# A change to a kernel

A Trainium2 kernel in raw Bass. Each change is traced through the code before it is run; then its result is given, and at the end why.

## The inputs

From the reference program:

~~~python
D_MODEL = 1024
BATCH = 1
SEQ = 1024
DEPTH = 2
DEC_BATCH = 8
DEC_SEQ = 4
PAST_LEN = 2048
PAGE_SIZE = 128
N_MIXERS = 4
GROUP_W = D_MODEL // N_MIXERS
HEAD_DIM = 64
N_HEADS = GROUP_W // HEAD_DIM
CONV_W = 3
DIL_PAIRS = ((128, 1), (512, 4), (2048, 16))
DIL_BLOCK = 128
MAX_WINDOW = 2048
DSA_TOPK = 256
DSA_QBLOCK = 128
IDX_HEADS = 4
IDX_DIM = 32
CHUNK = 128
GMLP_GROUPS = 4
ROPE_THETA = 500000.0
ROPE_FRAC = 4
D_FF = -(-8 * D_MODEL // (3 * 256)) * 256
EPS = 1e-6
SPLIT_SIZES = (GROUP_W,) * 9 + (IDX_HEADS * IDX_DIM, IDX_DIM, IDX_HEADS) + (GROUP_W,) * 2
PROJ_COLS = sum(SPLIT_SIZES)
ATTN_SCALE = HEAD_DIM ** -0.5
kernel_name = "hymba_conv_dilated_dsa_gmlp_step"
_drawn_inputs = setup_inputs
def setup_inputs(seed: int = 0) -> dict:
    key = jax.random.key(seed)
    ks = jax.random.split(key, 24)
    n_pages = PAST_LEN // PAGE_SIZE
    n_pool = (5 * DEC_BATCH * n_pages) // 4
    wb = min(MAX_WINDOW, PAST_LEN)
    def nrm(k, shape, s=1.0):
        return s * jax.random.normal(k, shape, jnp.float32)
    perm = jax.random.permutation(ks[8], n_pool)
    page_table = perm[:DEC_BATCH * n_pages].reshape(DEC_BATCH, n_pages).astype(jnp.int32)
    return {
        "x_prompt": nrm(ks[0], (BATCH, SEQ, D_MODEL)),
        "x_sample": nrm(ks[1], (DEC_BATCH, DEC_SEQ, D_MODEL)),
        "cache_conv_a": nrm(ks[2], (DEPTH, DEC_BATCH, CONV_W - 1, GROUP_W)),
        "cache_k_b": nrm(ks[3], (DEPTH, DEC_BATCH, wb, N_HEADS, HEAD_DIM)),
        "cache_v_b": nrm(ks[4], (DEPTH, DEC_BATCH, wb, N_HEADS, HEAD_DIM)),
        "cache_k_c": nrm(ks[5], (DEPTH, n_pool, PAGE_SIZE, N_HEADS, HEAD_DIM)),
        "cache_v_c": nrm(ks[6], (DEPTH, n_pool, PAGE_SIZE, N_HEADS, HEAD_DIM)),
        "cache_kidx_c": nrm(ks[7], (DEPTH, n_pool, PAGE_SIZE, IDX_DIM)),
        "page_table": page_table,
        "w_in": nrm(ks[9], (DEPTH, D_MODEL, PROJ_COLS), D_MODEL ** -0.5),
        "conv_w_a": nrm(ks[10], (DEPTH, CONV_W, GROUP_W), 0.5),
        "ln_g_d": 1.0 + nrm(ks[11], (DEPTH, GROUP_W), 0.05),
        "ln_b_d": nrm(ks[12], (DEPTH, GROUP_W), 0.02),
        "w_s_d": nrm(ks[13], (DEPTH, GMLP_GROUPS, CHUNK, CHUNK), CHUNK ** -0.5),
        "b_s_d": 1.0 + nrm(ks[14], (DEPTH, GMLP_GROUPS, CHUNK), 0.1),
        "w_o": nrm(ks[15], (DEPTH, D_MODEL, D_MODEL), D_MODEL ** -0.5),
        "w_gate": nrm(ks[16], (DEPTH, D_MODEL, D_FF), D_MODEL ** -0.5),
        "w_up": nrm(ks[17], (DEPTH, D_MODEL, D_FF), D_MODEL ** -0.5),
        "w_down": nrm(ks[18], (DEPTH, D_FF, D_MODEL), D_FF ** -0.5),
        "g_pre_mix": 1.0 + nrm(ks[19], (DEPTH, D_MODEL), 0.05),
        "g_post_mix": 1.0 + nrm(ks[20], (DEPTH, D_MODEL), 0.05),
        "g_pre_ffn": 1.0 + nrm(ks[21], (DEPTH, D_MODEL), 0.05),
        "g_post_ffn": 1.0 + nrm(ks[22], (DEPTH, D_MODEL), 0.05),
    }
def setup_inputs(seed=0):
    import zlib
    import numpy as np
    out = dict(_drawn_inputs(seed))
    spreads = {}
    factors = {'ln_b_d': 2.872}
    for name, (base, spread) in spreads.items():
        noise = np.random.default_rng([zlib.crc32(name.encode()), seed]).standard_normal(out[name].shape)
        drawn = base * np.exp(spread * noise) if base else spread * noise
        out[name] = __import__('jax').numpy.asarray(drawn.astype(out[name].dtype))
    for name, factor in factors.items():
        out[name] = (out[name] * factor).astype(out[name].dtype)
    return out
~~~

## The kernel

This version passes the check below. Parts that the changes do not touch are left out, as marked.

~~~python
from contextlib import ExitStack, contextmanager
import numpy as np
import concourse.bass as bass
from concourse import mybir
ALU = mybir.AluOpType
ACT = mybir.ActivationFunctionType
AX = mybir.AxisListType
F32 = mybir.dt.float32
BF16 = mybir.dt.bfloat16
I32 = mybir.dt.int32
F32R = mybir.dt.float32r
P = 128
D = 1024
DEPTH = 2
SEQ = 1024
DB, DT = 8, 4
PAST = 2048
PAGE = 128
PAGES = PAST // PAGE
POOL_PAGES = 5 * DB * PAGES // 4
GW = 256
NH, HD = 4, 64
IXH, IXD = 4, 32
TOPK = 256
FF = 2816
EPS = 1e-6
SCALE = HD ** -0.5
THETA = 500000.0
NEG = -1e30
TAKEN = -3e38
SQ = PAST // 4
SLOTS = [7, 6, 2, "s", 5, 4, 3]
KC = D // P
FC = FF // P
NS = DB * DT
TILES = SEQ // P + 1
PT = SEQ // P
# ... lines 38 to 46 left out
FAR_TILES = (PAST - 512) // 16 * DT // P
NEAR_TILES = 512 // P
BT = FAR_TILES + NEAR_TILES
CT = PAGES
# ... lines 51 to 59 left out
def constants():
# ... lines 61 to 73 left out
    own = hb[:, None] == b[None, :]
# ... lines 75 to 100 left out
    for name, half in (("rope_h", HD // 8), ("rope_i", IXD // 8)):
        inv = np.float32(THETA) ** (-np.arange(half, dtype=np.float32) / np.float32(half))
# ... lines 103 to 118 left out
        def sb(name, shape, dt=F32, stack=es):
            return stack.enter_context(nc.sbuf_tensor(name, shape, dt))
# ... lines 121 to 132 left out
        c.sb = sb
        c.ps = es.enter_context(nc.psum_tensor("ps", [P, NBANK, 512], F32))
        c.xpark = nc.dram_tensor("xpark", (P, KC * T), F32, kind="Internal").ap()
        c.ident = sb("ident", [P, P])
# ... lines 137 to 140 left out
        c.tables = sb("tables", [1, DB * PAGES], I32)
# ... lines 142 to 175 left out
def load_x(c, sem, st):
# ... lines 177 to 182 left out
    ps = c.ps
    with nc.Block() as block:
        @block.sync
        def _(sp):
# ... lines 187 to 190 left out
            for n in range(TILES):
# ... lines 192 to 194 left out
                src = io["x_prompt"][0, n * P:n * P + m, :] if n < PT else io["x_sample"].rearrange("b t d -> (b t) d")
# ... lines 196 to 222 left out
def store_y(c, sem, st):
# ... lines 224 to 228 left out
    ps = c.ps
    with nc.Block() as block:
        @block.sync
        def _(sp):
            for n in range(TILES):
                m = tok(n)
                sp.wait_ge(copied, 2 * (n + 1))
                dst = io["y_prompt"][0, n * P:n * P + m, :] if n < PT else io["y_sample"].rearrange("b t d -> (b t) d")
# ... lines 237 to 264 left out
    nc, io, ps, xT = c.nc, c.io, c.ps, c.xT
    sb = lambda n, shape: c.sb(f"a_{n}", shape, stack=st)
    g, sq, acc, rstd = sb("g", [P, KC]), sb("sq", [P, 2, T]), sb("acc", [P, T]), sb("rstd", [P, T])
    s = lambda n: c.layer_sem(f"a_{n}")
    g_in, parked, squared, added, summed, rooted, inverted, h_done = (
        s(n) for n in ("g_in", "parked", "squared", "added", "summed", "rooted", "inverted", "h_done"))
# ... lines 271 to 302 left out
    def sb(name, shape, dt=F32):
        return c.sb(name, shape, dt, stack=st)
    c.kT = {"b": c.xT[:, 0:2, :], "c": c.xT[:, 2:4, :]}
# ... lines 306 to 312 left out
    c.mask_c = sb("mask_c", [P, P * PT * (PT + 1) // 2], BF16)
    c.mask_s = sb("mask_s", [P, SQ + NS])
    c.vn = sb("vn", [P, TILES, GW])
    c.ext_p = sb("ext_p", [P, 2, SEQ + 2])
# ... lines 317 to 319 left out
def projections(c, st):
    nc, io, ps, hT, l = c.nc, c.io, c.ps, c.hT, c.l
    sb = lambda name, shape: c.sb(name, shape, stack=st)
# ... lines 323 to 340 left out
    TG = 4
    width = [sum(w for _, w in g) for g in groups]
    loads, at = [], [0, 0]
    for g, parts in enumerate(groups):
        at[g % 2] += 16 * len(parts)
        loads.append(at[g % 2])
    items = [(g, n) for g in range(TG) for n in range(TILES)]
# ... lines 348 to 362 left out
    with nc.Block() as block:
# ... lines 364 to 391 left out
        def _(pe):
            def turn(t):
# ... lines 394 to 429 left out
        def _(act):
# ... lines 431 to 445 left out
            for q in range(8):
                act.wait_ge(proj_done, NI + q + 1)
                i = NI + 3 * q
                for th in range(3):
                    a, b = th * TH, (th + 1) * TH
                    src = ps[:, (i + th) % 6, :]
# ... lines 452 to 457 left out
                    else:
                        dst = [None, None, c.mT[:, 0], c.mT[:, 1], c.acT[:, 0], c.acT[:, 1], c.mT[:, 6], c.mT[:, 7]][q]
# ... lines 460 to 532 left out
def conv_and_gate(c, st):
    nc, io, ps, l = c.nc, c.io, c.ps, c.l
    sb = lambda name, shape: c.sb(name, shape, stack=st)
# ... lines 536 to 551 left out
    with nc.Block() as block:
# ... lines 553 to 596 left out
        def _(dve):
# ... lines 598 to 610 left out
            nt = 0
# ... lines 612 to 638 left out
            for n in range(TILES):
                m = tok(n)
                dve.wait_ge(gated, n + 1)
                for k in range(2):
                    src, dst = ps[:, 4 + n % 2, k * P:k * P + m], gate_p[:, n % 2, k, 0:m]
                    b = bs[:, k, :]
                    if n == PT:
                        src, dst = (x.rearrange("p (b t) -> p b t", b=DB) for x in (src, dst))
# ... lines 647 to 652 left out
            dve.tensor_copy(state_t[:, :], ps[:NST, 3, 0:GW]).then_inc(state_copied, 1)
def select_keys(c, st):
    nc, io, ps, l = c.nc, c.io, c.ps, c.l
    sb = lambda name, shape, dt=F32: c.sb(name, shape, dt, stack=st)
    flat, used = c.hT[:, :, :].rearrange("p k t -> p (k t)"), [0]
    def of_h(*dims):
        a = used[0]
        used[0] += int(np.prod(dims))
        assert used[0] <= KC * T
        names = "abc"[:len(dims)]
        return flat[:, a:used[0]].rearrange(f"p ({' '.join(names)}) -> p {' '.join(names)}", **dict(zip(names, dims)))
    score = {n: of_h((n + 1) * P) for n in range(PT)[TOPK // P:]}
    score["s"] = sb("score_s", [P, SQ + NS])
    own, ixz = of_h(DB, P), of_h(DB, P)
# ... lines 667 to 670 left out
    room = relu[:, :, :, :].rearrange("p a b t -> p (a b t)").rearrange("p (a t) -> p a t", a=4)
    rep_heads, sum_quarter, new_ok = sb("rep_heads", [NS, P]), sb("sum_quarter", [P, 4, P]), sb("new_ok", [P, NS])
    same, before = sb("same_row", [P, P]), sb("before_row", [P, P])
# ... lines 674 to 677 left out
    slots = by_dve + by_act[0] + by_act[1]
# ... lines 679 to 696 left out
    items = [(n, a, min(512, (n + 1) * P - a)) for n in range(TOPK // P, PT) for a in range(0, (n + 1) * P, 512)]
# ... lines 698 to 700 left out
    with nc.Block() as block:
        @block.sync
        def _(sp):
            for dst, name in ((causal[:, :], "causal"), (own[:, :, :].rearrange("p b t -> p (b t)"), "own_col"), (rep_heads[:, :], "rep_heads"),
# ... lines 705 to 707 left out
                sp.dma_start(dst, io[name]).then_inc(in_, 16)
            for ch in range(HC):
                if ch >= 2:
                    sp.wait_ge(q["ki_turned"], 2 * (ch - 1))
                for b in range(DB):
                    for p_ in range(4):
                        i = b * PAGES + 4 * ch + p_
                        page = sp.value_load(c.tables[0:1, i:i + 1], min_val=0, max_val=POOL_PAGES - 1)
                        sp.dma_start(ki_in[32 * p_:32 * p_ + 32, ch % 2, b, :], page_keys[page]).then_inc(ki_sem[ch % 2], 16)
        @block.tensor
        def _(pe):
# ... lines 719 to 725 left out
            pe.wait_ge(relud, len(items))
# ... lines 727 to 731 left out
            pe.matmul(ps[:, 1, 0:IXH], rep_heads[:, :], c.wi[:NS, PT, :], start=True, stop=True).then_inc(q["w_up"], 1)
# ... lines 733 to 761 left out
        def _(act):
# ... lines 763 to 769 left out
            for i in range(2 * HC):
# ... lines 771 to 773 left out
                act.activation(ki_t[:, 4 * (i % 2):4 * (i % 2) + 4, :].rearrange("p b t -> p (b t)"), ps[:, 2, :], ACT.Copy).then_inc(q["ki_copied"], 1)
# ... lines 775 to 783 left out
            for j, x in enumerate(slots):
                N = SQ + NS if x == "s" else (x + 1) * P
                act.wait_ge(q["sel"], j + 1)
                dst = c.mask_s[:, :] if x == "s" else c.mask_c[:, mask_at(x)]
                act.activation(dst, room[:, 2 + j % 2, 0:N], ACT.Copy, bias=NEG, scale=-NEG).then_inc(q["mask"], 1)
        @block.vector
        def _(dve):
# ... lines 791 to 800 left out
            dve.tensor_copy(qi4[:, :, :, :], c.qi_tok[:, :].rearrange("p (h d) -> p h d", h=IXH).unsqueeze(2).to_broadcast([NS, 4, 4, IXD])).then_inc(q["qi4"], 1)
# ... lines 802 to 824 left out
            dve.tensor_tensor(ixz[:, :, :], ixf[:, :].unsqueeze(1).to_broadcast([P, DB, P]), own[:, :, :], ALU.mult).then_inc(q["ixz"], 1)
# ... lines 826 to 911 left out
            for j, x in enumerate(slots):
                X = score[x][:, :]
                N = X.shape[-1]
                above, equal, rank = room[:, 0, 0:N], room[:, 1, 0:N], room[:, 2 + j % 2, 0:N]
                step(dve.tensor_scalar(X, X, sign[:, at[x]], None, ALU.mult))
                if x == "s":
                    dve.tensor_scalar(above, X, kth[:, at[x]], None, ALU.is_gt, ALU.add, accum_out=part[:, :]).then_inc(q["part"], 1)
                    dve.wait_ge(q["part"], BITS + 3)
                    sum_quarters(count[:, at[x]])
                    dve.tensor_scalar(equal, X, kth[:, at[x]], None, ALU.is_equal, ALU.add, accum_out=part[:, :]).then_inc(q["part"], 1)
# ... lines 922 to 927 left out
                step(dve.tensor_scalar(rank_max[:, at[x]], count[:, at[x]], -1.0, TOPK + 0.5, ALU.mult, ALU.add))
                if j >= 2:
                    dve.wait_ge(q["mask"], j - 1)
                step(dve.tensor_tensor_scan(rank, equal, equal, 0.0, ALU.add, ALU.max))
# ... lines 932 to 934 left out
def attend_prompt(c, st):
    nc, io, ps = c.nc, c.io, c.ps
    sb = lambda name, shape, dt=F32: c.sb(name, shape, dt, stack=st)
    bias_b = sb("bias_b", [P, SEQ])
    S = sb("scores", [P, 2, SEQ])
    PTs = sb("probs_t", [P, 2, PT, P])
    O = sb("out_tok", [P, 2, GW])
    mx, sm, rs = sb("row_max", [P, 2]), sb("row_sum", [P, 2]), sb("row_inv", [P, 2])
    s = c.layer_sem
    in_, scored, biased, maxed, exped, turned, unloaded, pv_done, inv_done, out_done, o_turned, o_copied, s_freed = (
        s(f"at_{n}") for n in ("in", "scored", "biased", "maxed", "exped", "turned", "unloaded", "pv", "inv", "out", "o_turned", "o_copied", "s_freed"))
    jobs = [(x, n, h) for x in "bc" for n in range(PT) for h in range(NH)]
    batches = [(j, a, min(4, n + 1 - a)) for j, (x, n, h) in enumerate(jobs) for a in range(0, n + 1, 4)]
    of_job = [[b for b, (jj, _, _) in enumerate(batches) if jj == j] for j in range(len(jobs))]
    J = len(jobs)
    with nc.Block() as block:
# ... lines 951 to 954 left out
        def _(pe):
            def score(j):
# ... lines 957 to 960 left out
                N = (n + 1) * P
                for a in range(0, N, 512):
                    w = min(512, N - a)
                    ins = pe.matmul(ps[:, 2 * (j % 2) + a // 512, 0:w], c.mT[r:r + 64, c.chunk[x] + h // 2, cols(n)],
                                    c.kT[x][r:r + 64, h // 2, a:a + w], start=True, stop=True)
                ins.then_inc(scored, 1)
            def turn(j):
                pe.wait_ge(exped, j + 1)
                for b in of_job[j]:
                    _, a, nb = batches[b]
                    if b >= 2:
                        pe.wait_ge(unloaded, b - 1)
                    for q in range(nb):
                        ins = pe.transpose(ps[:, 4 + b % 2, q * P:(q + 1) * P], S[:, j % 2, (a + q) * P:(a + q + 1) * P], c.ident[:, :])
                    ins.then_inc(turned, 1)
            def values(j):
                x, n, h = jobs[j]
                pe.wait_ge(unloaded, of_job[j][-1] + 1)
                if j >= 1:
                    pe.wait_ge(out_done, j)
                for q in range(n + 1):
                    ins = pe.matmul(ps[:, 6, h * HD:(h + 1) * HD], PTs[:, j % 2, q, :], c.v[x][:, q, h * HD:(h + 1) * HD],
                                    start=(q == 0), stop=(q == n))
                ins.then_inc(pv_done, 1)
            def turn_out(t):
# ... lines 986 to 988 left out
                for k in range(2):
                    ins = pe.transpose(ps[:, 7, k * P:(k + 1) * P], O[:, t % 2, k * P:(k + 1) * P], c.ident[:, :])
                ins.then_inc(o_turned, 1)
            for j in range(J + 2):
                if j < J:
                    score(j)
                if 1 <= j <= J:
                    turn(j - 1)
                if j >= 2:
                    values(j - 2)
# ... lines 999 to 1002 left out
        def _(act):
            def unload(j):
                for b in of_job[j]:
                    _, a, nb = batches[b]
# ... lines 1007 to 1009 left out
                    act.activation(PTs[:, j % 2, a:a + nb, :].rearrange("p b t -> p (b t)"), ps[:, 4 + b % 2, 0:nb * P], ACT.Copy).then_inc(unloaded, 1)
            for j in range(J + 1):
                if j < J:
# ... lines 1013 to 1016 left out
                    act.activation(S[:, j % 2, 0:(n + 1) * P], S[:, j % 2, 0:(n + 1) * P], ACT.Exp, bias=mx[:, j % 2:j % 2 + 1],
                                   accum_out=sm[:, j % 2:j % 2 + 1]).then_inc(exped, 1)
# ... lines 1019 to 1021 left out
        def _(dve):
            def norm_out(j):
                x, n, h = jobs[j]
                dve.wait_ge(exped, j + 1)
                dve.reciprocal(rs[:, j % 2:j % 2 + 1], sm[:, j % 2:j % 2 + 1]).then_inc(inv_done, 1)
# ... lines 1027 to 1030 left out
                dve.tensor_scalar(O[:, (j // NH) % 2, h * HD:(h + 1) * HD], ps[:, 6, h * HD:(h + 1) * HD], rs[:, j % 2:j % 2 + 1],
                                  None, ALU.mult).then_inc(out_done, 1)
            def copy_out(t):
                x, n, _ = jobs[t * NH]
                dve.wait_ge(o_turned, t + 1)
                dve.tensor_copy(c.mT[:, c.chunk[x]:c.chunk[x] + 2, cols(n)],
                                ps[:, 7, 0:GW].rearrange("p (k t) -> p k t", k=2)).then_inc(o_copied, 1)
            dve.wait_ge(in_, 16)
            for j in range(J + 2):
                if j < J:
                    x, n, h = jobs[j]
                    N = (n + 1) * P
                    dve.wait_ge(scored, j + 1)
                    if j >= 2:
                        dve.wait_ge(turned, of_job[j - 2][-1] + 1)
                    bias = bias_b[:, SEQ - N:SEQ] if x == "b" else c.mask_c[:, mask_at(n)]
                    dve.scalar_tensor_tensor(out=S[:, j % 2, 0:N], in0=ps[:, 2 * (j % 2):2 * (j % 2) + 2, :].rearrange("p b t -> p (b t)")[:, 0:N],
                                             scalar=SCALE, in1=bias, op0=ALU.mult, op1=ALU.add).then_inc(biased, 1)
                    dve.wait_ge(biased, j + 1)
                    dve.tensor_reduce(mx[:, j % 2:j % 2 + 1], S[:, j % 2, 0:N], AX.X, ALU.max, negate=True).then_inc(maxed, 1)
                if j >= 2:
                    norm_out(j - 2)
                    if (j - 2) % NH == 1 and j - 2 > NH:
                        copy_out((j - 2) // NH - 1)
            copy_out(J // NH - 1)
def attend_sample(c, st):
    nc, io, ps, l = c.nc, c.io, c.ps, c.l
    sb = lambda name, shape, dt=F32: c.sb(name, shape, dt, stack=st)
    flat, used = c.hT[:, :, :].rearrange("p k t -> p (k t)"), [0]
    def of_h(*dims):
        a = used[0]
        used[0] += int(np.prod(dims))
# ... lines 1063 to 1293 stand in the diff
    def __init__(self, c, st, name, blocks, raw, hi, lo):
        self.blocks, self.raw, self.hi, self.lo = blocks, raw, hi, lo
        s = lambda n: c.layer_sem(f"{name}_{n}")
        self.loaded = [s(f"w_loaded{i}") for i in range(2)]
        self.hi_done, self.lo_done, self.used = s("w_hi"), s("w_lo"), s("w_used")
    def load(self, sp, j):
        src = self.blocks[j]
        if j >= 2:
            sp.wait_ge(self.lo_done, j - 1)
        sp.dma_start(self.raw[:, j % 2, 0:src.shape[1], :], src).then_inc(self.loaded[j % 2], 16)
    def split_hi(self, act, j):
        K = self.blocks[j].shape[1]
        act.wait_ge(self.loaded[j % 2], 16 * (j // 2 + 1))
        if j >= 2:
            act.wait_ge(self.used, j - 1)
        act.activation(self.hi[:, j % 2, 0:K, :], self.raw[:, j % 2, 0:K, :], ACT.Copy).then_inc(self.hi_done, 1)
    def split_lo(self, pool, j):
        K = self.blocks[j].shape[1]
        pool.wait_ge(self.hi_done, j + 1)
        pool.tensor_tensor(self.lo[:, j % 2, 0:K, :], self.raw[:, j % 2, 0:K, :], self.hi[:, j % 2, 0:K, :].bitcast(F32),
                           ALU.subtract).then_inc(self.lo_done, 1)
    def multiply(self, pe, j, out, x_hi, x_lo, before_chunk=None):
        K = self.blocks[j].shape[1]
        pe.wait_ge(self.lo_done, j + 1)
        for k in range(K):
            if before_chunk:
                before_chunk(k)
            for i, (w, x) in enumerate(((self.hi, x_hi), (self.hi, x_lo), (self.lo, x_hi))):
# ... lines 1322 to 1325 left out
def mix_out(c, st):
    nc, io, ps, l, xT, mT = c.nc, c.io, c.ps, c.l, c.xT, c.mT
    sb = lambda n, shape, dt=F32: c.sb(f"wo_{n}", shape, dt, stack=st)
# ... lines 1329 to 1333 left out
    x_in, g_in, m_hi, m_lo, copied, squared, added, summed, rooted, inverted, scaled, x_done, x_sq, x_add, h_raw, h_hi, h_lo, parked = (
        s(n) for n in ("x_in", "g_in", "m_hi", "m_lo", "copied", "squared", "added", "summed", "rooted", "inverted", "scaled",
                       "x_done", "x_sq", "x_add", "h_raw", "h_hi", "h_lo", "parked"))
    banks = lambda d: ps[:, 3 * (d % 2):3 * (d % 2) + 3, 0:TH]
    with nc.Block() as block:
# ... lines 1339 to 1351 left out
        def _(pe):
# ... lines 1353 to 1356 left out
            for r, total in enumerate((added, x_add)):
# ... lines 1358 to 1366 left out
        def _(act):
            W.split_hi(act, 0)
            for k in range(KC):
                act.activation(c.act_hi[:, k, :], mT[:, k, :], ACT.Copy).then_inc(m_hi, 1)
# ... lines 1371 to 1377 left out
            for r in range(2):
                act.wait_ge(summed, r + 1)
                act.activation(by3(rstd[:, :]), ps[:, 0:3, 0:TH], ACT.Sqrt, bias=c.eps[:, 0:1], scale=1.0 / D).then_inc(rooted, 1)
                for k in range(KC):
# ... lines 1382 to 1386 left out
                    else:
                        act.wait_ge(h_raw, k + 1)
                        act.activation(c.act_hi[:, k, :], mT[:, k, :], ACT.Copy).then_inc(h_hi, 1)
# ... lines 1390 to 1399 left out
        def _(dve):
# ... lines 1401 to 1409 left out
            dve.reciprocal(rstd[:, :], rstd[:, :]).then_inc(inverted, 1)
# ... lines 1411 to 1413 left out
            for k in range(KC):
# ... lines 1415 to 1417 left out
                dve.tensor_tensor(xT[:, k, :], xT[:, k, :], mT[:, k, :], ALU.add).then_inc(x_done, 1)
            dve.wait_ge(rooted, 2)
            dve.reciprocal(rstd[:, :], rstd[:, :]).then_inc(inverted, 1)
# ... lines 1421 to 1429 left out
def add_squares(pool, acc, sq, k, squared, added):
# ... lines 1431 to 1433 left out
    pool.tensor_tensor(acc[:, :], acc[:, :], sq[:, k % 2, :], ALU.add).then_inc(added, 1)
def ffn(c, st):
    nc, io, ps, l = c.nc, c.io, c.ps, c.l
    fT = c.xT
    PART = KC
    parts = [list(range(a, min(a + PART, FC))) for a in range(0, FC, PART)]
# ... lines 1440 to 1462 left out
    with nc.Block() as block:
# ... lines 1464 to 1468 left out
        def _(pe):
            for j, (kind, p_, i) in enumerate(kinds):
                if j >= 2 and j % 2 == 0:
                    pe.wait_ge(freed[0], j // 2)
                elif j >= 2:
                    prev = kinds[j - 2]
                    if prev[0] == "up":
                        pe.wait_ge(mul_done, sum(len(x) for x in parts[:prev[1]]) + prev[2] + 1)
# ... lines 1477 to 1502 left out
        def _(dve):
            n = 0
            for j, (kind, p_, i) in enumerate(kinds):
# ... lines 1506 to 1520 left out
                else:
                    dve.tensor_tensor(by3(fT[:, i, :]), banks(j), by3(fT[:, i, :]), ALU.add).then_inc(freed[j % 2], 1)
def ffn_norm(c, st):
    nc, io, ps, l, xT = c.nc, c.io, c.ps, c.l, c.xT
    sb = lambda n, shape: c.sb(f"fn_{n}", shape, stack=st)
# ... lines 1526 to 1529 left out
    with nc.Block() as block:
# ... lines 1531 to 1541 left out
        def _(act):
# ... lines 1543 to 1547 left out
            act.activation(by3(rstd[:, :]), ps[:, 0:3, 0:TH], ACT.Sqrt, bias=c.eps[:, 0:1], scale=1.0 / D).then_inc(rooted, 1)
        @block.vector
        def _(dve):
# ... lines 1551 to 1553 left out
            dve.reciprocal(rstd[:, :], rstd[:, :]).then_inc(inverted, 1)
            dve.wait_ge(inverted, 1)
            dve.wait_ge(x_in, 32)
            for k in range(KC):
                dve.scalar_tensor_tensor(out=xT[:, k, :], in0=xT[:, k, :], scalar=g[:, k:k + 1], in1=rstd[:, :],
                                         op0=ALU.mult, op1=ALU.mult).then_inc(scaled, 1)
                if k:
                    dve.wait_ge(scaled, k)
                    dve.tensor_tensor(xT[:, k - 1, :], xT[:, k - 1, :], xin[:, k - 1, :], ALU.add).then_inc(x_done, 1)
            dve.wait_ge(scaled, KC)
            dve.tensor_tensor(xT[:, KC - 1, :], xT[:, KC - 1, :], xin[:, KC - 1, :], ALU.add).then_inc(x_done, 1)
# ... lines 1565 to 1573 left out
def build(nc, shapes):
    io = {n: nc.dram_tensor(f"in_{n}", sh, dt, kind="ExternalInput").ap() for n, (sh, dt) in shapes.items()}
    for n, sh in _OUTS:
        io[n] = nc.dram_tensor(f"out_{n}", sh, F32, kind="ExternalOutput").ap()
# ... lines 1578 to 1587 left out
~~~

## The check

Each version is built for the chip and then run in the instruction-level simulator with its race detector on. The run must end, and the outputs must be finite and agree with the reference within bounds. A version can fail by a data race, a semaphore race, a deadlock, NaN or inf, wrong values, a read of memory that it has not written, or a refusal by the build. The simulator fills memory that was never written with NaN and refuses most reads of bytes that still belong to an earlier tile.

## Change 1, to the kernel above

~~~diff
--- before.py
+++ after.py
@@ -1063,231 +1063,264 @@
         assert used[0] <= KC * T
         names = "abc"[:len(dims)]
         return flat[:, a:used[0]].rearrange(f"p ({' '.join(names)}) -> p {' '.join(names)}", **dict(zip(names, dims)))
+    tiles = {"b": BT, "c": CT}
     own = of_h(DB, P)
+    qz = {x: of_h(2, DB, P) for x in "bc"}
+    S = {x: of_h(tiles[x] * P + NS) for x in "bc"}
+    qf = {x: sb(f"q_rows_{x}", [P, 2, P]) for x in "bc"}
     rep_quarter = sb("rep_quarter", [P, 4, P])
     bias_sb = sb("bias_sb", [P, BT * P + NS])
-    qf = sb("q_rows", [P, 2, P])
-    qz = of_h(2, DB, P)
-    kin = sb("k_in", [P, 3, 4, GW])
+    KSLOTS, VSLOTS = 4, 4
+    kin = sb("k_in", [P, KSLOTS, 4, GW])
     kt = c.acT.rearrange("p k t -> p (k t)")[:, 0:2048].rearrange("p (i a t) -> p i a t", i=2, a=2)
-    S = of_h(PAST + NS)
-    PTs = sb("probs_s_t", [P, PAGES + 1, P])
+    PTs = {x: sb(f"probs_s_t_{x}", [P, tiles[x] + 1, P]) for x in "bc"}
     VP = 8
-    vin = sb("v_in", [P, 2, VP, GW])
-    mx, sm, rs = sb("max_s", [P, 1]), sb("sum_s", [P, 1]), sb("inv_s", [P, 1])
+    rooms = [sb("v_in", [P, VP * GW])[:, :], c.vn[:, 0:VP, :].rearrange("p t n -> p (t n)"),
+             c.ext_p[:, :, :].rearrange("p k t -> p (k t)")[:, 0:VP * GW], c.mask_c[:, 0:2 * VP * GW].bitcast(F32)]
+    vin = [room.rearrange("p (t n) -> p t n", t=VP) for room in rooms]
+    mx, sm, rs = ({x: sb(f"{n}_{x}", [P, 1]) for x in "bc"} for n in ("max_s", "sum_s", "inv_s"))
     s = c.layer_sem
-    names = ("const", "qf", "qz", "k_turned", "k_copied",
+    names = ("const", "qf", "qz", "k_turned", "k0_copied", "k1_copied",
              "qk", "masked", "new_keys", "s_copied", "max", "exp", "inv", "norm", "p_turned", "p_copied", "pv", "out")
     q = {n: s(f"sm_{n}") for n in names}
-    k_sem = [s(f"sm_k_in{i}") for i in range(3)]
-    v_sem = [s(f"sm_v_in{i}") for i in range(2)]
+    k_sem = [[s(f"sm_k_in{u}_{i}") for i in range(KSLOTS)] for u in range(2)]
+    v_sem = [[s(f"sm_v_in{u}_{i}") for i in range(VSLOTS)] for u in range(2)]
     scol = slice(SEQ, T)
     pool = {"k": io["cache_k_c"][l].rearrange("g s h d -> g s (h d)"), "v": io["cache_v_c"][l].rearrange("g s h d -> g s (h d)")}
     win = {"k": io["cache_k_b"][l].rearrange("b s h d -> b s (h d)"), "v": io["cache_v_b"][l].rearrange("b s h d -> b s (h d)")}
-    chunks = {"b": [(0, 4), (4, BT - 4)], "c": [(4 * i, 4) for i in range(CT // 4)]}
-    kitems = [(x, ci, a, nt, b) for x in "cb" for ci, (a, nt) in enumerate(chunks[x]) for b in range(DB)]
-    vitems = {"c": [(b, a, VP) for b in range(DB) for a in range(0, CT, VP)], "b": [(b, 0, BT) for b in range(DB)]}
-    vall = [("c", *v) for v in vitems["c"]] + [("b", *v) for v in vitems["b"]]
-    def window_tile(dst, which, b, t):
-        if t < FAR_TILES:
+    chunks = {"b": [(0, FAR_TILES), (FAR_TILES, NEAR_TILES)], "c": [(4 * i, 4) for i in range(CT // 4)]}
+    kitems = [(x, ci, a, nt, b) for x in "bc" for ci, (a, nt) in enumerate(chunks[x]) for b in range(DB)]
+    NKB = len(chunks["b"]) * DB
+    vitems = [("b", b, 0, BT) for b in range(DB)] + [("c", b, a, VP) for b in range(DB) for a in range(0, CT, VP)]
+    NVB = DB
+    values_after = {NKB + 8 + 3 * j: j for j in range(NVB)}
+    assert max(values_after) < len(kitems)
+    TURN_AT = NKB + 7
+    EXP_AT = NKB
+    def parts(which, x, b, a, nt, dst):
+        if x == "c":
+            return [(b * PAGES + a + t, dst[:, t, :], pool[which]) for t in range(nt)]
+        out = []
+        for t in range(a, min(a + nt, FAR_TILES)):
             src = win[which][b, t * 16 * (P // DT):(t + 1) * 16 * (P // DT), :].rearrange("(g r) n -> g r n", r=16)[:, 0:DT, :]
-            return dst, src
-        a = PAST - 512 + (t - FAR_TILES) * P
-        return dst, win[which][b, a:a + P, :]
-    kat, vat = [], []
-    cnt = [0] * 3
-    for i, (x, ci, a, nt, b) in enumerate(kitems):
-        cnt[i % 3] += 16 * nt
-        kat.append(cnt[i % 3])
-    cnt = [0] * 2
-    for i, (x, b, a, nt) in enumerate(vall):
-        cnt[i % 2] += 16 * nt
-        vat.append(cnt[i % 2])
-    VOFF = len(vitems["c"])
+            out.append((None, dst[:, t - a, :], src))
+        if a + nt > FAR_TILES:
+            src = win[which][b, PAST - 512:PAST, :].rearrange("(t p) n -> p t n", p=P)
+            out.append((None, dst[:, FAR_TILES - a:BT - a, :], src))
+        return out
+    k_parts = [parts("k", x, b, a, nt, kin[:, i % KSLOTS]) for i, (x, ci, a, nt, b) in enumerate(kitems)]
+    v_parts = [parts("v", x, b, a, nt, vin[i % VSLOTS]) for i, (x, b, a, nt) in enumerate(vitems)]
+    def wait_loads(pe, parts_of, sems, slots, i):
+        for u in range(2):
+            n = sum(len(parts_of[j][u::2]) for j in range(i % slots, i + 1, slots))
+            pe.wait_ge(sems[u][i % slots], 16 * n)
+    pgroups = [(x, a, min(4, tiles[x] - a)) for x in "bc" for a in range(0, tiles[x], 4)]
+    pgroups = [g for g in pgroups if g[0] == "b"] + [("b", BT, 0)] + [g for g in pgroups if g[0] == "c"] + [("c", CT, 0)]
+    NGB = sum(1 for g in pgroups if g[0] == "b")
+    def fetch(eng, transfers, done):
+        for place, dst, src in transfers:
+            if place is not None:
+                src = src[eng.value_load(c.tables[0:1, place:place + 1], min_val=0, max_val=POOL_PAGES - 1)]
+            eng.dma_start(dst, src).then_inc(done, 16)
+    ask_v = {NKB + 3 * j: j for j in range(VSLOTS)}
+    ask_v.update({i + 1: VSLOTS + j for i, j in values_after.items()})
+    def load_k(eng, turn, i):
+        if i >= KSLOTS:
+            eng.wait_ge(q["k_turned"], 2 * (i - KSLOTS + 1))
+        fetch(eng, k_parts[i][turn::2], k_sem[turn][i % KSLOTS])
+    def load_v(eng, turn, i):
+        if i >= VSLOTS:
+            eng.wait_ge(q["pv"], i - VSLOTS + 1)
+        fetch(eng, v_parts[i][turn::2], v_sem[turn][i % VSLOTS])
+    def load_step(eng, turn, i):
+        if i + KSLOTS < len(kitems):
+            load_k(eng, turn, i + KSLOTS)
+        if i in ask_v:
+            load_v(eng, turn, ask_v[i])
+    def load_rest(eng, turn):
+        for j in range(max(v for i, v in ask_v.items() if i < len(kitems)) + 1, len(vitems)):
+            load_v(eng, turn, j)
     with nc.Block() as block:
         @block.sync
         def _(sp):
             for dst, name in ((own[:, :, :].rearrange("p b t -> p (b t)"), "own_col"), (rep_quarter[:, :, :].rearrange("p q r -> p (q r)"), "rep_quarter"),
                               (bias_sb[:, :], "bias_sb")):
                 sp.dma_start(dst, io[name]).then_inc(q["const"], 16)
-            def load_k(i):
-                x, ci, a, nt, b = kitems[i]
-                if i >= 3:
-                    sp.wait_ge(q["k_turned"], 2 * (i - 2))
-                for t in range(nt):
-                    dst = kin[:, i % 3, t, :]
-                    if x == "c":
-                        page = sp.value_load(c.tables[0:1, b * PAGES + a + t:b * PAGES + a + t + 1], min_val=0, max_val=POOL_PAGES - 1)
-                        sp.dma_start(dst, pool["k"][page]).then_inc(k_sem[i % 3], 16)
-                    else:
-                        d_, s_ = window_tile(dst, "k", b, a + t)
-                        sp.dma_start(d_, s_).then_inc(k_sem[i % 3], 16)
-            def load_v(i):
-                x, b, a, nt = vall[i]
-                if i >= 2:
-                    sp.wait_ge(q["pv"], i - 1)
-                for t in range(nt):
-                    dst = vin[:, i % 2, t, :]
-                    if x == "c":
-                        page = sp.value_load(c.tables[0:1, b * PAGES + a + t:b * PAGES + a + t + 1], min_val=0, max_val=POOL_PAGES - 1)
-                        sp.dma_start(dst, pool["v"][page]).then_inc(v_sem[i % 2], 16)
-                    else:
-                        d_, s_ = window_tile(dst, "v", b, a + t)
-                        sp.dma_start(d_, s_).then_inc(v_sem[i % 2], 16)
-            nkc = sum(1 for k in kitems if k[0] == "c")
-            for i in range(nkc):
-                load_k(i)
-            load_v(0)
-            load_v(1)
-            for i in range(2, VOFF):
-                load_v(i)
-            for i in range(nkc, len(kitems)):
-                load_k(i)
-            for i in range(VOFF, len(vall)):
-                load_v(i)
+            for i in range(KSLOTS):
+                load_k(sp, 0, i)
+            for i in range(len(kitems)):
+                load_step(sp, 0, i)
+            load_rest(sp, 0)
         @block.tensor
         def _(pe):
-            si = 0
-            nki = 0
-            for xi, x in enumerate("cb"):
-                pe.wait_ge(q["qz"], 2 * (xi + 1))
-                for ci, (a, nt) in enumerate(chunks[x]):
-                    sbank = si % 2
-                    if si >= 2:
-                        pe.wait_ge(q["s_copied"], si - 1)
-                    for b in range(DB):
-                        i = nki
-                        pe.wait_ge(k_sem[i % 3], kat[i])
-                        for hp in range(2):
-                            if i >= 1:
-                                pe.wait_ge(q["k_copied"], 2 * (i - 1) + hp + 1)
-                            for t in range(nt):
-                                ins = pe.transpose(ps[:, 2 + hp, t * P:(t + 1) * P], kin[:, i % 3, t, hp * P:(hp + 1) * P], c.ident[:, :])
-                            ins.then_inc(q["k_turned"], 1)
-                        for hp in range(2):
-                            pe.wait_ge(q["k_copied"], 2 * i + hp + 1)
-                            ins = pe.matmul(ps[:, sbank, 0:nt * P], qz[:, hp, b, :], kt[:, i % 2, hp, 0:nt * P],
-                                            start=(b == 0 and hp == 0), stop=(x == "b" and b == DB - 1 and hp == 1))
-                        ins.then_inc(q["qk"], 1)
-                        if x == "c" and b == DB - 1:
-                            pe.wait_ge(q["const"], 48)
-                            pe.matmul(ps[:, sbank, 0:512], rep_quarter[:, ci, :], c.mask_s[:, 0:SQ],
-                                      start=False, stop=True).then_inc(q["masked"], 1)
-                        nki += 1
-                    si += 1
-                if si >= 2:
-                    pe.wait_ge(q["s_copied"], si - 1)
+            si, gi = [0], [0]
+            def turn_probs(x):
+                pe.wait_ge(q["norm"], 1 if x == "b" else 2)
+                while gi[0] < len(pgroups) and pgroups[gi[0]][0] == x:
+                    g, (_, a, nt) = gi[0], pgroups[gi[0]]
+                    if g >= 2:
+                        pe.wait_ge(q["p_copied"], g - 1)
+                    if nt == 0:
+                        ins = pe.transpose(ps[:NS, 4 + g % 2, 0:P], S[x][:, a * P:a * P + NS], c.ident[:, :])
+                    for t in range(nt):
+                        ins = pe.transpose(ps[:, 4 + g % 2, t * P:(t + 1) * P], S[x][:, (a + t) * P:(a + t + 1) * P], c.ident[:, :])
+                    ins.then_inc(q["p_turned"], 1)
+                    gi[0] += 1
+            def values(i):
+                x, b, a, nt = vitems[i]
+                if i in (0, NVB):
+                    pe.wait_ge(q["p_copied"], NGB if x == "b" else len(pgroups))
+                    if x == "c":
+                        pe.wait_ge(q["out"], 4)
+                    for hp in range(2):
+                        pe.matmul(ps[:, 6 + hp, 0:64], c.v[x][:NS, PT, hp * P:(hp + 1) * P], PTs[x][:NS, tiles[x], hp * 64:(hp + 1) * 64],
+                                  start=True, stop=False, skip_group_check=True)
+                wait_loads(pe, v_parts, v_sem, VSLOTS, i)
+                for t in range(nt):
+                    for hp in range(2):
+                        fin = i in (NVB - 1, len(vitems) - 1) and t == nt - 1
+                        ins = pe.matmul(ps[:, 6 + hp, 0:64].rearrange("p (h r) -> p h r", h=2)[:, :, b * DT:(b + 1) * DT],
+                                        vin[i % VSLOTS][:, t, hp * P:(hp + 1) * P],
+                                        PTs[x][:, a + t, hp * 64:(hp + 1) * 64].rearrange("p (h r) -> p h r", h=2)[:, :, b * DT:(b + 1) * DT],
+                                        start=False, stop=fin, skip_group_check=True)
+                ins.then_inc(q["pv"], 1)
+            def turn_keys(i):
+                x, ci, a, nt, b = kitems[i]
+                wait_loads(pe, k_parts, k_sem, KSLOTS, i)
                 for hp in range(2):
-                    ins = pe.matmul(ps[:, si % 2, 0:NS], qf[:, hp, :], c.kT[x][:, hp, scol], start=(hp == 0), stop=(hp == 1 and x == "b"))
+                    if i >= 1:
+                        pe.wait_ge(q[f"k{hp}_copied"], i)
+                    for t in range(nt):
+                        ins = pe.transpose(ps[:, 2 + hp, t * P:(t + 1) * P], kin[:, i % KSLOTS, t, hp * P:(hp + 1) * P], c.ident[:, :])
+                    ins.then_inc(q["k_turned"], 1)
+            def scores(i):
+                x, ci, a, nt, b = kitems[i]
+                if b == 0:
+                    pe.wait_ge(q["qz"], 2 if x == "b" else 4)
+                    if si[0] >= 2:
+                        pe.wait_ge(q["s_copied"], si[0] - 1)
+                for hp in range(2):
+                    pe.wait_ge(q[f"k{hp}_copied"], i + 1)
+                    ins = pe.matmul(ps[:, si[0] % 2, 0:nt * P], qz[x][:, hp, b, :], kt[:, i % 2, hp, 0:nt * P],
+                                    start=(b == 0 and hp == 0), stop=(x == "b" and b == DB - 1 and hp == 1))
+                ins.then_inc(q["qk"], 1)
+                if b < DB - 1:
+                    return
                 if x == "c":
-                    ins = pe.matmul(ps[:, si % 2, 0:NS], rep_quarter[:, 3, :], c.mask_s[:, SQ:], start=False, stop=True)
+                    pe.matmul(ps[:, si[0] % 2, 0:SQ], rep_quarter[:, ci, :], c.mask_s[:, 0:SQ], start=False, stop=True).then_inc(q["masked"], 1)
+                si[0] += 1
+                if ci < len(chunks[x]) - 1:
+                    return
+                if si[0] >= 2:
+                    pe.wait_ge(q["s_copied"], si[0] - 1)
+                for hp in range(2):
+                    ins = pe.matmul(ps[:, si[0] % 2, 0:NS], qf[x][:, hp, :], c.kT[x][:, hp, scol], start=(hp == 0), stop=(hp == 1 and x == "b"))
+                if x == "c":
+                    ins = pe.matmul(ps[:, si[0] % 2, 0:NS], rep_quarter[:, 3, :], c.mask_s[:, SQ:], start=False, stop=True)
                 ins.then_inc(q["new_keys"], 1)
-                si += 1
-                tiles = CT if x == "c" else BT
-                pe.wait_ge(q["norm"], xi + 1)
-                for bt in range((tiles + 3) // 4 + 1):
-                    gi = bt + (0 if x == "c" else CT // 4 + 1)
-                    if gi >= 2:
-                        pe.wait_ge(q["p_copied"], gi - 1)
-                    if bt == (tiles + 3) // 4:
-                        ins = pe.transpose(ps[:NS, 4 + gi % 2, 0:P], S[:, tiles * P:tiles * P + NS], c.ident[:, :])
-                    else:
-                        for t in range(min(4, tiles - 4 * bt)):
-                            ins = pe.transpose(ps[:, 4 + gi % 2, t * P:(t + 1) * P], S[:, (4 * bt + t) * P:(4 * bt + t + 1) * P], c.ident[:, :])
-                    ins.then_inc(q["p_turned"], 1)
-                pe.wait_ge(q["p_copied"], CT // 4 + 1 if x == "c" else CT // 4 + 1 + (BT + 3) // 4 + 1)
-                if xi == 1:
-                    pe.wait_ge(q["out"], 4)
-                for hp in range(2):
-                    pe.matmul(ps[:, 6 + hp, 0:64], c.v[x][:NS, PT, hp * P:(hp + 1) * P], PTs[:NS, tiles, hp * 64:(hp + 1) * 64],
-                              start=True, stop=False, skip_group_check=True)
-                for vi, (b, a, nt) in enumerate(vitems[x]):
-                    i = vi + (0 if x == "c" else VOFF)
-                    pe.wait_ge(v_sem[i % 2], vat[i])
-                    for t in range(nt):
-                        for hp in range(2):
-                            fin = vi == len(vitems[x]) - 1 and t == nt - 1
-                            ins = pe.matmul(ps[:, 6 + hp, 0:64].rearrange("p (h r) -> p h r", h=2)[:, :, b * DT:(b + 1) * DT],
-                                            vin[:, i % 2, t, hp * P:(hp + 1) * P],
-                                            PTs[:, a + t, hp * 64:(hp + 1) * 64].rearrange("p (h r) -> p h r", h=2)[:, :, b * DT:(b + 1) * DT],
-                                            start=False, stop=fin, skip_group_check=True)
-                    ins.then_inc(q["pv"], 1)
+                si[0] += 1
+            pe.wait_ge(q["const"], 48)
+            for i in range(len(kitems) + 1):
+                if i < len(kitems):
+                    turn_keys(i)
+                if i >= 1:
+                    scores(i - 1)
+                if i == TURN_AT:
+                    turn_probs("b")
+                if i in values_after:
+                    values(values_after[i])
+            turn_probs("c")
+            for i in range(NVB, len(vitems)):
+                values(i)
         @block.scalar
         def _(act):
-            def exps(xi):
-                N = (CT if xi == 0 else BT) * P + NS
-                act.wait_ge(q["max"], xi + 1)
-                act.activation(S[:, 0:N], S[:, 0:N], ACT.Exp, bias=mx[:, 0:1], accum_out=sm[:, 0:1]).then_inc(q["exp"], 1)
+            def exps(x):
+                act.wait_ge(q["max"], 1 if x == "b" else 2)
+                act.activation(S[x][:, :], S[x][:, :], ACT.Exp, bias=mx[x][:, 0:1], accum_out=sm[x][:, 0:1]).then_inc(q["exp"], 1)
+            def copy_probs(x):
+                for g, (x_, a, nt) in enumerate(pgroups):
+                    if x_ != x:
+                        continue
+                    act.wait_ge(q["p_turned"], g + 1)
+                    if nt == 0:
+                        act.activation(PTs[x][:NS, a, :], ps[:NS, 4 + g % 2, 0:P], ACT.Copy).then_inc(q["p_copied"], 1)
+                    else:
+                        act.activation(PTs[x][:, a:a + nt, :].rearrange("p b t -> p (b t)"), ps[:, 4 + g % 2, 0:nt * P], ACT.Copy).then_inc(q["p_copied"], 1)
+            for i in range(KSLOTS):
+                load_k(act, 1, i)
             for i, (x, ci, a, nt, b) in enumerate(kitems):
                 if i >= 2:
                     act.wait_ge(q["qk"], i - 1)
-                for hp in range(2):
-                    act.wait_ge(q["k_turned"], 2 * i + hp + 1)
-                    act.activation(kt[:, i % 2, hp, 0:nt * P], ps[:, 2 + hp, 0:nt * P], ACT.Copy).then_inc(q["k_copied"], 1)
-                if i == CT // 4 * DB - 1:
-                    exps(0)
-            exps(1)
+                act.wait_ge(q["k_turned"], 2 * i + 1)
+                act.activation(kt[:, i % 2, 0, 0:nt * P], ps[:, 2, 0:nt * P], ACT.Copy).then_inc(q["k0_copied"], 1)
+                load_step(act, 1, i)
+                if i == EXP_AT:
+                    exps("b")
+                if i == TURN_AT:
+                    copy_probs("b")
+            exps("c")
+            copy_probs("c")
+            load_rest(act, 1)
         @block.vector
         def _(dve):
             dve.wait_ge(q["const"], 48)
-            si, gi = 0, 0
-            for xi, x in enumerate("cb"):
-                if xi:
-                    dve.wait_ge(q["new_keys"], 1)
-                dve.memset(qf[:, :, :], 0.0).then_inc(q["qf"], 1)
-                dve.wait_ge(q["qf"], 3 * xi + 1)
+            for x in "bc":
+                dve.memset(qf[x][:, :, :], 0.0).then_inc(q["qf"], 1)
+            dve.wait_ge(q["qf"], 2)
+            for xi, x in enumerate("bc"):
                 for hp in range(2):
                     for hl in range(2):
                         h = 2 * hp + hl
-                        ins = dve.tensor_copy(qf[64 * hl:64 * hl + 64, hp, h * NS:(h + 1) * NS],
+                        ins = dve.tensor_copy(qf[x][64 * hl:64 * hl + 64, hp, h * NS:(h + 1) * NS],
                                               c.mT[64 * hl:64 * hl + 64, c.chunk[x] + hp, scol])
-                    ins.then_inc(q["qf"], 1)
-                dve.wait_ge(q["qf"], 3 * xi + 3)
+                ins.then_inc(q["qf"], 1)
+                dve.wait_ge(q["qf"], 3 + xi)
                 for hp in range(2):
-                    dve.tensor_tensor(qz[:, hp, :, :], qf[:, hp, :].unsqueeze(1).to_broadcast([P, DB, P]), own[:, :, :], ALU.mult).then_inc(q["qz"], 1)
-                for ci, (a, nt) in enumerate(chunks[x]):
-                    if x == "c":
-                        dve.wait_ge(q["masked"], ci + 1)
-                        dve.tensor_scalar(S[:, a * P:(a + nt) * P], ps[:, si % 2, 0:nt * P], SCALE, None, ALU.mult).then_inc(q["s_copied"], 1)
-                    else:
-                        if ci == 0:
-                            dve.wait_ge(q["p_turned"], CT // 4 + 1)
-                        dve.wait_ge(q["qk"], DB * (CT // 4 + ci + 1))
-                        dve.scalar_tensor_tensor(out=S[:, a * P:(a + nt) * P], in0=ps[:, si % 2, 0:nt * P], scalar=SCALE,
-                                                 in1=bias_sb[:, a * P:(a + nt) * P], op0=ALU.mult, op1=ALU.add).then_inc(q["s_copied"], 1)
-                    si += 1
-                tiles = CT if x == "c" else BT
-                N = tiles * P + NS
-                dve.wait_ge(q["new_keys"], xi + 1)
-                if x == "c":
-                    dve.tensor_scalar(S[:, tiles * P:N], ps[:, si % 2, 0:NS], SCALE, None, ALU.mult).then_inc(q["s_copied"], 1)
-                else:
-                    dve.scalar_tensor_tensor(out=S[:, tiles * P:N], in0=ps[:, si % 2, 0:NS], scalar=SCALE, in1=bias_sb[:, tiles * P:N],
-                                             op0=ALU.mult, op1=ALU.add).then_inc(q["s_copied"], 1)
-                si += 1
-                dve.wait_ge(q["s_copied"], si)
-                dve.tensor_reduce(mx[:, :], S[:, 0:N], AX.X, ALU.max, negate=True).then_inc(q["max"], 1)
-                dve.wait_ge(q["exp"], xi + 1)
-                dve.reciprocal(rs[:, :], sm[:, :]).then_inc(q["inv"], 1)
-                dve.wait_ge(q["inv"], xi + 1)
-                dve.tensor_scalar(S[:, 0:N], S[:, 0:N], rs[:, 0:1], None, ALU.mult).then_inc(q["norm"], 1)
-                if xi:
-                    dve.wait_ge(q["pv"], VOFF)
-                nb = (tiles + 3) // 4
-                for bt in range(nb + 1):
-                    dve.wait_ge(q["p_turned"], gi + 1)
-                    if bt == nb:
-                        ins = dve.tensor_copy(PTs[:NS, tiles, :], ps[:NS, 4 + gi % 2, 0:P])
-                    else:
-                        w = min(4, tiles - 4 * bt)
-                        ins = dve.tensor_copy(PTs[:, 4 * bt:4 * bt + w, :].rearrange("p b t -> p (b t)"), ps[:, 4 + gi % 2, 0:w * P])
-                    ins.then_inc(q["p_copied"], 1)
-                    gi += 1
-                dve.wait_ge(q["pv"], VOFF if x == "c" else len(vall))
+                    dve.tensor_tensor(qz[x][:, hp, :, :], qf[x][:, hp, :].unsqueeze(1).to_broadcast([P, DB, P]), own[:, :, :], ALU.mult).then_inc(q["qz"], 1)
+            def copy_out(x):
+                dve.wait_ge(q["pv"], NVB if x == "b" else len(vitems))
                 for hp in range(2):
                     for hl in range(2):
                         dve.tensor_copy(c.mT[64 * hl:64 * hl + 64, c.chunk[x] + hp, scol],
                                         ps[64 * hl:64 * hl + 64, 6 + hp, hl * NS:(hl + 1) * NS]).then_inc(q["out"], 1)
+            def copy_keys(i):
+                _, _, _, nt, _ = kitems[i]
+                if i >= 2:
+                    dve.wait_ge(q["qk"], i - 1)
+                dve.wait_ge(q["k_turned"], 2 * i + 2)
+                dve.tensor_copy(kt[:, i % 2, 1, 0:nt * P], ps[:, 3, 0:nt * P]).then_inc(q["k1_copied"], 1)
+            si = 0
+            copy_keys(0)
+            for xi, x in enumerate("bc"):
+                for ci, (a, nt) in enumerate(chunks[x]):
+                    for b in range(DB):
+                        i = (NKB if x == "c" else 0) + ci * DB + b + 1
+                        if i < len(kitems):
+                            copy_keys(i)
+                    if x == "c":
+                        dve.wait_ge(q["masked"], ci + 1)
+                        dve.tensor_scalar(S[x][:, a * P:(a + nt) * P], ps[:, si % 2, 0:nt * P], SCALE, None, ALU.mult).then_inc(q["s_copied"], 1)
+                    else:
+                        dve.wait_ge(q["qk"], DB * (ci + 1))
+                        dve.scalar_tensor_tensor(out=S[x][:, a * P:(a + nt) * P], in0=ps[:, si % 2, 0:nt * P], scalar=SCALE,
+                                                 in1=bias_sb[:, a * P:(a + nt) * P], op0=ALU.mult, op1=ALU.add).then_inc(q["s_copied"], 1)
+                    si += 1
+                N = tiles[x] * P
+                dve.wait_ge(q["new_keys"], xi + 1)
+                if x == "c":
+                    dve.tensor_scalar(S[x][:, N:], ps[:, si % 2, 0:NS], SCALE, None, ALU.mult).then_inc(q["s_copied"], 1)
+                else:
+                    dve.scalar_tensor_tensor(out=S[x][:, N:], in0=ps[:, si % 2, 0:NS], scalar=SCALE, in1=bias_sb[:, N:],
+                                             op0=ALU.mult, op1=ALU.add).then_inc(q["s_copied"], 1)
+                si += 1
+                dve.wait_ge(q["s_copied"], si)
+                dve.tensor_reduce(mx[x][:, :], S[x][:, :], AX.X, ALU.max, negate=True).then_inc(q["max"], 1)
+                dve.wait_ge(q["exp"], xi + 1)
+                dve.reciprocal(rs[x][:, :], sm[x][:, :]).then_inc(q["inv"], 1)
+                dve.wait_ge(q["inv"], xi + 1)
+                dve.tensor_scalar(S[x][:, :], S[x][:, :], rs[x][:, 0:1], None, ALU.mult).then_inc(q["norm"], 1)
+            copy_out("b")
+            copy_out("c")
 def by3(ap):
     return ap.rearrange("p (a t) -> p a t", a=3)
 class WeightStream:
~~~

### Trace

1. The diff in order.
 - Tables: `qz`, `S`, `qf`, `PTs`, `mx/sm/rs` become per-group dicts. `kin` grows from 3 to 4 slots. `vin` becomes 4 rooms, three of them borrowed from `c.vn`, `c.ext_p` and `c.mask_c`.
 - Semaphores: `k_copied` splits into `k0_copied` (ACT) and `k1_copied` (DVE). `k_sem` and `v_sem` are now per queue and per slot.
 - Schedule: group "b" goes first. `values_after`, `TURN_AT`, `EXP_AT` and `ask_v` interleave value work with key items. `parts` merges the near window into one DMA.
 - SP and ACT: each issues half of the loads through `load_step` and `load_rest`.
 - PE: `turn_keys(i)` runs one item ahead of `scores(i-1)`; banks 0/1, 2/3, 4/5, 6/7.
 - ACT: bank 2 key copies, exps, probability copies. DVE: bank 3 key copies, score scaling, softmax, output copies.

2. Constants. `FAR_TILES` = 1536//16*4//128 = 3, `NEAR_TILES` = 4, so BT = 7; CT = 16. `chunks["b"]` has 2 entries, so NKB = 16. `chunks["c"]` has 4, so `kitems` has 16 + 32 = 48. `vitems` has 8 + 16 = 24, with NVB = 8. The `of_h` use is 1024 + 2·2048 + 928 + 2080 = 8128 floats, within KC·T = 8·1056 = 8448. The named buffers change by +4096 (kin), −8192 (v_in), +4096 (PTs) and +1024 (q_rows) bytes plus a few small columns, about 1 KiB of growth.

3. Do the borrowed rooms fit? `c.vn[:, 0:8, :]` is 2048 floats; `ext_p` has 2·1026 = 2052 and gives 2048; `mask_c` has 128·36 = 4608 bf16, and 4096 of them bitcast to 2048 floats. The shapes fit. Whether an earlier use of `ext_p` is finished by then rests on lines left out.

4. Do the merged window loads land where expected? Chunk (3, 4) gives an empty far loop and one part into `dst[:, 0:4]` from rows 1536..2047 as p t n, the same rows as the former four tiles. Item (0, 7) for V gives three far parts and one into `dst[:, 3:7]`, so 4 parts, two per queue. Far chunks of K have 3 parts: two on SP and one on ACT. Placement holds.

5. Can a load semaphore be met by the wrong increments? The Trainium skill says two DMAs in flight sharing a semaphore can fill each other's count. Here `wait_loads` asks for the full cumulative count per queue and slot. The next K load of a slot waits `k_turned >= 2*(i - KSLOTS + 1)`, which follows PE's wait on both queues for the older item. Item 4 needs `k_turned` 2, reached after `turn_keys(0)`. Counts stay separate.

6. Key pipeline, first trips. PE turns item 0 into banks 2 and 3 (`k_turned` 2). ACT copies bank 2 (`k0_copied` 1) and DVE bank 3 (`k1_copied` 1). PE turns item 1 after those, then `scores(0)` with `qz` ≥ 2. Item 2 of `kt` reuses half 0 under `qk >= 1`. `qf` is 2 after the memsets and 3 or 4 after the last of each group's four copies; DVE is strict FIFO per the Trainium skill, and the count follows the last copy. No gap.

7. Does the exp of "b" stall the pipeline? At i = 16 ACT publishes `k0_copied` = 17 before `exps("b")`. DVE has run `copy_keys(16)`, so `k1_copied` = 17; `qk` ≥ 16 comes from `scores(15)` at PE's trip 16, and `new_keys` there needs only `s_copied` ≥ 1. DVE then raises `max`, ACT raises `exp`, DVE raises `norm`. At trip 23 PE runs three probability groups, ACT copies them in its own trip 23, and `p_copied` reaches 3 = NGB. `values(0)` at trip 24 can start. This stretch moves.

8. Is each V item loaded? The lines are
 `ask_v = {NKB + 3 * j: j for j in range(VSLOTS)}` and
 `ask_v.update({i + 1: VSLOTS + j for i, j in values_after.items()})`.
 The first gives 16:0, 19:1, 22:2, 25:3. `values_after` is 24:0, 27:1, 30:2, 33:3, ..., 45:7, so the update gives 25:4, 28:5, 31:6, 34:7, 37:8, 40:9, 43:10, 46:11. Key 25 occurs in both. `update` replaces 3 by 4, so no step asks for V item 3.

9. Could another place issue it? `load_rest` starts at `max(...) + 1` over steps below 48; the largest is 11 (at 46), so it issues 12..23. The initial loops issue only `load_k`. `load_v` has no other caller. Item 3 is issued by neither queue.

10. What does PE do then? Trip 24 runs `values(0)`, trip 27 `values(1)`, trip 30 `values(2)`: items 0..2 were asked at 16, 19 and 22, so `pv` reaches 3. Item 4 (step 25, `pv` ≥ 1) and item 5 (step 28, `pv` ≥ 2) load slots 0 and 1; item 6 loads slot 2 at step 31 under `pv` ≥ 3.
 Trip 33 calls `values(3)`. `wait_loads` for slot 3 covers j = 3 only: `v_parts[3][0::2]` has 2 parts, so PE waits `v_sem[0][3]` ≥ 32. Its value is 0.

11. Can anything raise `v_sem[0][3]`? The next user of slot 3 is item 7, asked at step 34, and `load_v` puts `eng.wait_ge(q["pv"], 4)` ahead of it. `pv` is 3 until `values(3)` finishes. Also, step 34 first calls `load_k(38)`, which needs `k_turned` ≥ 70; PE has turned items 0..33, giving 68. SP therefore blocks there, and ACT blocks at its trip 34 for `k_turned` ≥ 69. DVE blocks at `copy_keys(34)` for `k_turned` ≥ 70. All four are held by PE, which waits for a DMA never issued. The cycle is closed on every schedule.

12. Remaining places, briefly. Banks 4/5 are written by PE under `p_copied` and read by ACT under `p_turned`. Banks 6/7 for "c" wait for `out` ≥ 4. Bank 0 or 1 reuse waits for `s_copied`. All compute operands that touch PSUM are on PE, ACT or DVE, and the new ACT-issued DMAs are plain copies. No earlier fault shows in these lines.

13. Weighing. The key 25 collision in `ask_v` drops V item 3, and its wait at PE trip 33 cannot be met in the first layer. The room reuse of step 3 is only an unseen possibility. The forecast is a hang.

Verdict before the run: it deadlocks (chance of passing: 2 in 100).

### Result

The version deadlocked.

~~~text
DeadlockException: Deadlock detected!
simulate(): machine quiescent with 7 timeline(s) still parked — deadlock:
  Core 0: PE waits for SP, SP waits for PE.
  The program has branches, so an instruction said to be still to come may never run.
  Core 0: PE is stuck at I-12175 (EventSemaphore, just before kernel.py:1182): sm_v_in0_3 (Sem223) is 0 and must be >= 32. SP I-10066 (DMACopy, kernel.py:1124) would add 16, but comes 11 instructions after I-10024, where SP is stuck; 17 more instructions would add to it.
  Core 0: SP is stuck at I-10024 (TensorLoad, kernel.py:1123): sm_k_turned (Sem197) is 68 and must be >= 70. PE I-11582 (Matmult, kernel.py:1194) adds 1 on each pass of its loop, and PE is stuck in that loop at I-12175; 95 more instructions would add to it.
  Core 0: ACT is stuck at I-13886 (Activation, kernel.py:1255): sm_k_turned (Sem197) is 68 and must be >= 69. PE I-11582 (Matmult, kernel.py:1194) adds 1 on each pass of its loop, and PE is stuck in that loop at I-12175; 95 more instructions would add to it.
  Core 0: PL is stuck at I-15704 (EventSemaphore): barrier_Pool_Activation_PE_DVE_SP_gather (Sem96) is 0 and must be >= 4. ACT I-316 (Drain, just after kernel.py:284) adds 1 on each pass of its loop, and ACT is stuck in that loop at I-13886; 75 more instructions would add to it.
  Core 0: DVE is stuck at I-15629 (TensorCopy, kernel.py:1291): sm_k_turned (Sem197) is 68 and must be >= 70. PE I-11582 (Matmult, kernel.py:1194) adds 1 on each pass of its loop, and PE is stuck in that loop at I-12175; 95 more instructions would add to it.
~~~

## Trying a fix

Step 8 found it: `update` overwrites key 25 of `ask_v`, dropping V item 3. Hence `sm_v_in0_3` is 0 against 32 at PE, while SP, ACT and DVE need `sm_k_turned` beyond 68. A repair can give items 0 to 3 steps that the update does not use.

~~~diff
--- before.py
+++ after.py
@@ -1123,5 +1123,5 @@
                 src = src[eng.value_load(c.tables[0:1, place:place + 1], min_val=0, max_val=POOL_PAGES - 1)]
             eng.dma_start(dst, src).then_inc(done, 16)
-    ask_v = {NKB + 3 * j: j for j in range(VSLOTS)}
+    ask_v = {NKB + 2 * j: j for j in range(VSLOTS)}
     ask_v.update({i + 1: VSLOTS + j for i, j in values_after.items()})
     def load_k(eng, turn, i):
~~~

Items 0 to 3 are asked at steps 16, 18, 20 and 22, and items 4 to 11 at 25 to 46, so no key repeats. Each later request waits for a `pv` count that PE reaches one trip earlier, and `load_rest` still starts at 12. No space is added. The remaining risk is that item 3 now fills the room in `mask_c`, and that the later half of the block runs for the first time. Chance of passing: 88 in 100.

The patched version passed the check.

The run passed: the deadlock is gone and the trips behind it agree with the reference. The patched version was not run on a chip. The patch cures the fault: item 3 has a step of its own. It adds no wait; what it gives up is the spacing of three for the first requests. The merge could also be mended: its `assert` bounds `values_after` only and would miss another repeated key.

## Why change 1 failed

The deciding rule comes from the code's own language: a dict `update` replaces the value of an equal key, silently. Before the change, plain loops called `load_v` for each index in turn, so none could be skipped. A chip would hang too, since the Trainium skill's page on debugging hangs names unsatisfiable semaphore waits as a cause; not run there.

The trace in hindsight. Step 8 decided it by listing both key sets; steps 9 to 11 followed the missing load to the waits that the message shows.

One false count, in step 11: "All four are held by PE" follows a list of three queues, SP, ACT and DVE; PE itself is the fourth.

Step 3 left the end of earlier uses of `ext_p` to lines left out. The patched version keeps the same borrowed rooms and passed, so the simulator accepts that reuse there; for a chip this stays open. The trace named no second fault, and the run showed none.

To carry over. When a load schedule is a dict built from two key sequences and merged with `update`, list both sequences and check that no key repeats and that every item that is waited for is requested.
